# A change to a kernel

A Trainium2 kernel in raw Bass. Each change is traced through the code before it is run; then its result is given, and at the end why.

## The inputs

From the reference program:

~~~python
D_MODEL = 1024
BATCH = 1
SEQ = 512
DEPTH = 2
DEC_BATCH = 8
DEC_SEQ = 16
PAST_LEN = 512
CHUNK = 64
N_AB = (DEPTH + 1) // 2
N_ATT = DEPTH // 2
D_A = D_MODEL // 2
HEAD_A = 64
H_A = D_A // HEAD_A
DECAY_LORA = 64
AAA_LORA = 64
GATE_LORA = 128
A_COLS = 3 * D_A + DECAY_LORA + AAA_LORA + GATE_LORA
LNX_EPS = 64e-5
D_B = D_MODEL - D_A
GROUP_CH = 16
N_GROUPS = D_B // GROUP_CH
P_STATE = 64
AB_COLS = A_COLS + D_B
HEAD_DIM = 64
N_HEADS = D_MODEL // HEAD_DIM
N_KV = 4
GQ = N_HEADS // N_KV
WINDOW = 128
WIN_CHUNKS = WINDOW // CHUNK
WIN_BUF = min(WINDOW, PAST_LEN)
QKV_COLS = (N_HEADS + 2 * N_KV) * HEAD_DIM
SCALE = HEAD_DIM ** -0.5
D_FF = 4 * D_MODEL
RMS_EPS = 1e-6
kernel_name = 'hybrid_rwkv7_s5_swa_stream_step'
~~~

The reference program's inputs, by name, type and shape:

~~~text
x_prompt: float32 [1, 512, 1024]
x_sample: float32 [8, 16, 1024]
state_rwkv: float32 [1, 8, 8, 64, 64]
state_shift: float32 [1, 8, 1792]
state_ssm_re: float32 [1, 8, 32, 64]
state_ssm_im: float32 [1, 8, 32, 64]
cache_k: float32 [1, 8, 128, 4, 64]
cache_v: float32 [1, 8, 128, 4, 64]
norm_mix: float32 [2, 1024]
norm_ffn: float32 [2, 1024]
ab_w_in: float32 [1, 1024, 2304]
ab_mu: float32 [1, 1792]
rwkv_w0: float32 [1, 512]
rwkv_w2: float32 [1, 64, 512]
rwkv_a0: float32 [1, 512]
rwkv_a2: float32 [1, 64, 512]
rwkv_g2: float32 [1, 128, 512]
rwkv_k_k: float32 [1, 512]
rwkv_k_a: float32 [1, 512]
rwkv_r_k: float32 [1, 8, 64]
rwkv_lnx_w: float32 [1, 512]
rwkv_lnx_b: float32 [1, 512]
s5_lam_re: float32 [1, 32, 64]
s5_lam_im: float32 [1, 32, 64]
s5_log_dt: float32 [1, 32]
s5_b_re: float32 [1, 32, 64, 16]
s5_b_im: float32 [1, 32, 64, 16]
s5_c_re: float32 [1, 32, 16, 64]
s5_c_im: float32 [1, 32, 16, 64]
s5_d: float32 [1, 512]
s5_w_glu: float32 [1, 512, 512]
ab_w_out: float32 [1, 1024, 1024]
att_w_qkv: float32 [1, 1024, 1536]
att_q_norm: float32 [1, 64]
att_k_norm: float32 [1, 64]
att_sinks: float32 [1, 16]
att_w_out: float32 [1, 1024, 1024]
ffn_w1: float32 [2, 1024, 4096]
ffn_w2: float32 [2, 4096, 1024]
~~~

## The kernel

This version passes the check below. Parts that the changes do not touch are left out, as marked.

~~~python
from contextlib import ExitStack
import concourse.bass as bass
from concourse import mybir
F32 = mybir.dt.float32
F32R = mybir.dt.float32r
ALU = mybir.AluOpType
ACT = mybir.ActivationFunctionType
AX = mybir.AxisListType
P = 128
D = 1024
KT = D // P
NP_TOK, NB, ST = 512, 8, 16
# ... lines 13 to 15 left out
A_TILES = 14
# ... lines 17 to 23 left out
SLOT = 2048
# ... lines 25 to 35 left out
N_IN, N_OUT, N_FF, N_QKV = 9, 4, 4, 6
MLP = 2 * FF_GROUPS * N_FF
SLOTS = N_IN + N_OUT + MLP + N_QKV + N_OUT + MLP
# ... lines 39 to 60 left out
def hybrid_step(nc, xT, w, prm, cst, shift, w2a2, g2, wglu, bc5, h05, s0, ckT, cv, cko, cvo,
                y, o_shift, o_srw, o_prw, o_s5p, o_s5s, o_kv, o_ck, o_cv):
    with ExitStack() as ctx:
# ... lines 64 to 67 left out
        WR = sb("WR", [P, 2, SLOT])
# ... lines 69 to 89 left out
        WH = sb("WH", [P, 2, SLOT], F32R)
        WL = sb("WL", [P, 2, SLOT], F32R)
# ... lines 92 to 99 left out
        with ExitStack() as c3:
# ... lines 101 to 138 left out
            WG = WR[:, 0].rearrange("p (k c) -> p k c", k=4)
# ... lines 140 to 184 left out
        def w_block(r, low, b):
            if b < 4:
                return (WL if low else WH)[:, r, b * BLK:(b + 1) * BLK]
# ... lines 188 to 232 left out
        w_in = [sem("w_in0"), sem("w_in1")]
        w_split = sem("w_split")
        wh_in = [sem("wh_in0"), sem("wh_in1")]
        unit_done = sem("unit_done")
# ... lines 237 to 286 left out
        AO = N_IN + N_OUT + MLP + N_QKV
# ... lines 288 to 297 left out
        for name, n in [("in", N_IN), ("out", N_OUT)] + mlp_stages[0] + [("qkv", N_QKV), ("ao", N_OUT)] + mlp_stages[1]:
# ... lines 299 to 347 left out
            n = len(GROUPS[g])
            return PS[:, BANK[g]:BANK[g] + 2, at:at + 64 * n].rearrange("p c (i k) -> p i c k", k=64)
        def wa_bank(p, low):
            return 4 if p == 0 else 6
        LN_AT = 272
        def kk_at(p):
            return 0 if p == 0 else 256
        def kk_back_bank(p):
            return 4 if p == 0 else 6
        def bonus_bank(p):
            return 2 if p == 0 else 6
        def ln_bank(p):
            return 4 if p == NPAIR - 1 else 6
        def active(l):
            return [g for g in range(3) if LEVELS[g] > l]
        def lvn(p, l, g):
            return p * LV_PAIR + sum(len(active(m)) for m in range(l)) + active(l).index(g)
        @block.sync
        def _(sp):
            sp.dma_start(PR[:, :], prm).then_inc(params_in, 16)
            sp.dma_start(X[:, 0], xT[:, 0]).then_inc(x_in[0], 16)
            sp.dma_start(WR[:, 0], w[0]).then_inc(w_in[0], 16)
            for k in range(1, KT):
                sp.dma_start(X[:, k], xT[:, k]).then_inc(x_in[k], 16)
            sp.dma_start(CS[:, 0:2 * P], cst[:, 0:2 * P]).then_inc(ones_in, 16)
            sp.dma_start(WR[:, 1], w[1]).then_inc(w_in[1], 16)
            sp.dma_start(CS[:, 2 * P:C_RST], cst[:, 2 * P:C_RST]).then_inc(cst_in, 16)
            def load(i):
                for r in range(2):
                    sp.wait_ge(w_split, 4 * i + (2 * r - 2))
                    sp.dma_start(WR[:, r], w[bass.ds(2 * i + r, 1)].rearrange("a p c -> p (a c)")).then_inc(w_in[r], 16)
            def load_in(n):
                sp.wait_ge(w_split, 2 * n - 2)
                sp.dma_start(WR[:, n % 2], w[n]).then_inc(w_in[n % 2], 16)
            def toeplitz(j5):
                sp.wait_ge(gs5_evac, j5 + 1)
                sp.dma_start(GD[j5], GS5).then_inc(gd_out, 16)
                sp.wait_ge(gd_out, 16 * (j5 + 1))
                if j5 > 0:
                    sp.wait_ge(y5_done, j5)
                rows = GD[j5].rearrange("(g c) x -> c g x", c=16)
                for n in range(L5):
                    sp.dma_start(TOE[16 * (7 - n):16 * (8 - n), :, 16 * n:P], rows[:, :, 0:P - 16 * n]).then_inc(toe_in, 16)
            load_in(2)
            load_in(3)
            load_in(4)
            load_in(5)
            toeplitz(0)
            load_in(6)
            load_in(7)
            toeplitz(1)
            toeplitz(2)
            load_in(8)
            toeplitz(3)
            load_in(9)
            sp.wait_ge(w_split, 2 * N_IN)
            sp.dma_start(WG, wglu).then_inc(glu_w_in, 16)
            for a in range(4):
                sp.wait_ge(g_out, a + 1)
                sp.dma_start(YD[a], UC[:, a].rearrange("p g c -> p (g c)")).then_inc(yd_out, 16)
                sp.wait_ge(yd_out, 16 * (a + 1))
            for a in range(4):
                rows = YD[a].rearrange("(t c) (g n) -> g c t n", c=16, g=8)
                for g in range(8):
                    sp.dma_start(UF[16 * g:16 * g + 16, a], rows[g]).then_inc(y_relayout[a], 16)
            for k in range(KT):
                if k != 4:
                    sp.dma_start(X[:, k], xT[:, k]).then_inc(x_in[k], 16)
            sp.wait_ge(glu_done, 8)
            sp.wait_ge(cs_ready, NPAIR)
            sp.dma_start(X[:, 4], xT[:, 4]).then_inc(x_in[4], 16)
            sp.dma_start(WR[:, 0], w[N_IN + 1]).then_inc(w_in[0], 16)
            sp.wait_ge(w_split, 2 * N_IN + 2)
            sp.dma_start(WR[:, 1], w[N_IN + 2]).then_inc(w_in[1], 16)
            with sp.Fori((N_IN + 3) // 2, SLOTS // 2) as i:
                load(i)
            if SLOTS % 2:
                sp.wait_ge(w_split, 2 * (SLOTS - 2))
                sp.dma_start(WR[:, 0], w[SLOTS - 1]).then_inc(w_in[0], 16)
        @block.gpsimd
        def _(pool):
            def wslot(i):
                return w[i] if isinstance(i, int) else w[bass.ds(i, 1)].rearrange("a p c -> p (a c)")
            def split(r, k, reused):
                if reused:
                    pool.wait_ge(unit_done, 4 * k + (2 * r - 2))
                pool.dma_start(WH[:, r], wslot(2 * k + r)).then_inc(wh_in[r], 16)
                pool.wait_ge(w_in[r], 16 * k + 16)
                pool.wait_ge(wh_in[r], 16 * k + 16)
                nc.gpsimd.tensor_tensor(WL[:, r], WR[:, r], WH[:, r].bitcast(F32), ALU.subtract).then_inc(w_split, 2)
            def split_down(l, g, i):
                slot = stages[f"dn{l}0"][0] + i
                r, k = slot % 2, slot // 2
                pool.wait_ge(unit_done, 16 * g + 2 * (slot - 1))
                pool.dma_start(WH[:, r, 0:3 * BLK], w[bass.ds(8 * g + slot, 1), :, 0:3 * BLK].rearrange("a p c -> p (a c)")
                               ).then_inc(wh_in[r], 16)
                pool.wait_ge(w_in[r], 64 * g + (16 * k + 16))
                pool.wait_ge(wh_in[r], 64 * g + (16 * k + 16))
                pool.wait_ge(sums_ready, sums(l, g, SUMS_AT[1][2] if i == 0 else SUMS_AT[i][3]))
                for b in (A11, A12, A22):
                    cols = slice(b * BLK, (b + 1) * BLK)
                    last = nc.gpsimd.tensor_tensor(WL[:, r, cols], WR[:, r, cols], WH[:, r, cols].bitcast(F32), ALU.subtract)
                last.then_inc(w_split, 2)
            def split_up(l, g, i):
                slot = stages[f"up{l}0"][0] + i
                r, k = slot % 2, slot // 2
                pool.wait_ge(unit_done, 16 * g + 2 * (slot - 1))
                pool.dma_start(WH[:, r], w[bass.ds(8 * g + slot, 1)].rearrange("a p c -> p (a c)")).then_inc(wh_in[r], 16)
                pool.wait_ge(w_in[r], 64 * g + (16 * k + 16))
                pool.wait_ge(wh_in[r], 64 * g + (16 * k + 16))
                nc.gpsimd.tensor_tensor(WL[:, r], WR[:, r], WH[:, r].bitcast(F32), ALU.subtract).then_inc(w_split, 2)
            def mlp(l):
                with pool.Fori(0, FF_GROUPS) as g:
                    for i in range(N_FF):
                        split_up(l, g, i)
                    for i in range(N_FF):
                        split_down(l, g, i)
            o = sequencer(pool, pool_seq)
            gt, M, A, S_ = nc.gpsimd.tensor_tensor, ALU.mult, ALU.add, ALU.subtract
            def mix(tile, dst):
                zp = Z[:, tile, 1 + NP_TOK:ZW].rearrange("p (b t) -> p b t", b=NB)
                ds_ = dst[:, NP_TOK:T].rearrange("p (b t) -> p b t", b=NB)
                gt(dst[:, 0:NP_TOK], Z[:, tile, 0:NP_TOK], Z[:, tile, 1:1 + NP_TOK], S_)
                o(gt(ds_, zp[:, :, 0:ST], zp[:, :, 1:1 + ST], S_))
                o(gt(dst, dst, prm_col("mu", tile).broadcast_to((P, T)), M))
                gt(dst[:, 0:NP_TOK], dst[:, 0:NP_TOK], Z[:, tile, 1:1 + NP_TOK], A)
                return gt(ds_, ds_, zp[:, :, 1:1 + ST], A)
            def masked(a, src):
                four = (P, 4, 2, 64)
                return gt(TM3[:, a].rearrange("p b (h k) -> p b h k", h=2), src.unsqueeze(1).broadcast_to(four),
                          ROWM.unsqueeze(2).unsqueeze(3).broadcast_to(four), M).then_inc(um_ready, 1)
            def rwkv():
                pool.wait_ge(mixed, 3)
                mix(0, RKV[:, 0]).then_inc(r_mixed, 1)
                pool.wait_ge(unit_done, 2 * N_IN)
                nc.gpsimd.memset(SG[:, 0], 0.0).then_inc(rwkv_zeros, 1)
                for p in range(NPAIR):
                    pool.wait_ge(tr_done, 5 * p + 5)
                    pool.wait_ge(tok_ready, 5 * p + 1)
                    masked(0, TOK[:, 4, 0].rearrange("p (h k) -> p h k", h=2))
                    masked(2, TOK[:, 4, 2].rearrange("p (h k) -> p h k", h=2))
                    pool.wait_ge(au_ready, 3 * p + 1)
                    masked(1, AU[:, 4, :, 1])
            pool.dma_start(WH[:, 0], w[0]).then_inc(wh_in[0], 16)
            pool.wait_ge(wh_in[0], 16)
# ... lines 493 to 502 stand in the diff
            pool.wait_ge(ab_out, NPAIR - 1)
            for i in range(N_IN, N_IN + N_OUT):
                split(i % 2, i // 2, True)
            mlp(0)
            for i in range(AO - N_QKV, AO + N_OUT):
                split(i % 2, i // 2, True)
            mlp(1)
        @block.tensor
        def _(pe):
            mm, tr = nc.tensor.matmul, nc.tensor.transpose
            def norm(L):
                if L == 0:
                    pe.wait_ge(ones_in, 16)
                pe.wait_ge(sq_added, (KT - 1) * (L + 1))
                for h in range(2):
                    last = mm(PS[:, 4 + h, 0:HALF], ONES, SC[:, 3, h * HALF:(h + 1) * HALF], start=True, stop=True)
                last.then_inc(norm_sum, 1)
            def xn_wait(n):
                def wait(k):
                    pe.wait_ge(xn_hi, n * KT + k + 1)
                    pe.wait_ge(xn_lo, n * KT + k + 1)
                return wait
            def slot_as_ready(name, xh, xl, kt, wait, order, L=None):
                s0 = stages[name][0]
                if name == "in":
                    pe.wait_ge(wh_in[0], 16)
                else:
                    pe.wait_ge(w_split, 2 * s0 + 2)
                wh = WH[:, s0 % 2].rearrange("p (k c) -> p k c", k=kt)
                wl = WL[:, s0 % 2].rearrange("p (k c) -> p k c", k=kt)
                if s0 > 0:
                    pe.wait_ge(unit_evac, 2 * s0 - (2 if name == "qkv" else 0))
                for n, k in enumerate(order):
                    wait(n)
                    if name == "in" and n == 1:
                        pe.wait_ge(w_split, 2)
                        for j in range(2):
                            for h in range(2):
                                mm(PS[:, 2 * j + h, 0:HALF], wl[:, order[0], j * P:(j + 1) * P],
                                   xh[:, order[0], h * HALF:(h + 1) * HALF], start=False, stop=False)
                    for j in range(2):
                        for h in (range(2) if kt == KT else [j]):
                            out = PS[:, 2 * j + (h if kt == KT else 0), 0:HALF]
                            cols = slice(h * HALF, (h + 1) * HALF)
                            wc = slice(j * P, (j + 1) * P) if kt == KT else slice(0, P)
                            mm(out, wh[:, k, wc], xh[:, k, cols], start=(n == 0), stop=False)
                            mm(out, wh[:, k, wc], xl[:, k, cols], start=False, stop=False)
                            if name != "in" or n > 0:
                                last = mm(out, wl[:, k, wc], xh[:, k, cols], start=False, stop=(n == kt - 1))
                        if n == kt - 1:
                            last.then_inc(unit_done, 1)
                    if L is not None and n == (KT - 1 if L == 0 else 2):
                        norm(L)
            def slot(name, i, u, xh, xl, kt, first=None, between=None):
                s0 = stages[name][0]
                par = (s0 + u) % 2
                pe.wait_ge(w_split, 2 * i + 2 * (s0 + 1))
                wh = WH[:, par].rearrange("p (k c) -> p k c", k=kt)
                wl = WL[:, par].rearrange("p (k c) -> p k c", k=kt)
                for j in range(2):
                    bank = first[j] if first else 2 * j
                    if name == "in" and i == 2:
                        pe.wait_ge(unit_evac, j + 1)
                    elif bank < 4:
                        pe.wait_ge(unit_evac, 2 * i + (2 * s0 + j - 1))
                    if bank == 4:
                        pe.wait_ge(rms_ready, 1)
                    for h in (range(2) if kt == KT else [j]):
                        out = PS[:, bank + (h if kt == KT else 0), 0:HALF]
                        cols = slice(h * HALF, (h + 1) * HALF)
                        wc = slice(j * P, (j + 1) * P) if kt == KT else slice(0, P)
                        for k in range(kt):
                            mm(out, wh[:, k, wc], xh[:, k, cols], start=(k == 0), stop=False)
                            mm(out, wh[:, k, wc], xl[:, k, cols], start=False, stop=False)
                            last = mm(out, wl[:, k, wc], xh[:, k, cols], start=False, stop=(k == kt - 1))
                            if h == 1 and k == kt - 1 and between:
                                last.then_inc(unit_done, 1)
                            if between:
                                between(48 * j + 24 * h + 3 * k + 3)
                    if not between:
                        last.then_inc(unit_done, 1)
            def stage(name, xh, xl, kt, wait=None, order=None, L=None):
                if wait:
                    slot_as_ready(name, xh, xl, kt, wait, order or range(kt), L)
                    slot(name, 1, 1, xh, xl, kt)
                with pe.Fori(1 if wait else 0, stages[name][1] // 2) as i:
                    for u in range(2):
                        slot(name, 2 * i + u, u, xh, xl, kt)
            def s5_transposes(j5):
# ... lines 592 to 720 left out
            def bonus(p):
# ... lines 722 to 724 left out
                else:
                    pe.wait_ge(unit_evac, 2 * N_IN)
# ... lines 727 to 899 left out
            def front(p):
# ... lines 901 to 910 left out
                if p == 0:
                    pe.wait_ge(unit_evac, 2 * N_IN - 1)
# ... lines 913 to 1110 left out
            def ao_part(j, ks):
                s0 = stages["ao"][0]
                wh = WH[:, s0 % 2].rearrange("p (k c) -> p k c", k=KT)
                wl = WL[:, s0 % 2].rearrange("p (k c) -> p k c", k=KT)
                wc = slice(j * P, (j + 1) * P)
                for k in ks:
# ... lines 1117 to 1122 left out
                    if k == KT - 1:
                        last.then_inc(unit_done, 1)
            def qkv_attention():
# ... lines 1126 to 1131 left out
                pe.wait_ge(w_split, 2 * AO + 2)
# ... lines 1133 to 1158 left out
                with pe.Fori(1, N_OUT // 2) as i:
                    for u in range(2):
                        slot("ao", 2 * i + u, u, XHB, XLB, KT)
            def up_slot(l, g, i):
                at = stages[f"up{l}0"][0] + i
                wh, wl = [x[:, at % 2].rearrange("p (k c) -> p k c", k=KT) for x in (WH, WL)]
                pe.wait_ge(w_split, 16 * g + 2 * (at + 1))
                for j in range(2):
# ... lines 1167 to 1182 left out
                    last.then_inc(unit_done, 1)
            def down_slot(l, g, s):
# ... lines 1185 to 1206 left out
                pe.wait_ge(w_split, 16 * g + 2 * (at + 1))
# ... lines 1208 to 1215 left out
                for n in range(P6 if s == 0 else P1, 7):
# ... lines 1217 to 1220 left out
                    if n == P7:
                        last.then_inc(unit_done, 2)
                    else:
                        last.then_inc(product_done, 1)
            def mlp(l, n):
# ... lines 1226 to 1231 left out
                with pe.Fori(1, FF_GROUPS) as g:
# ... lines 1233 to 1238 left out
            for i in range(2, N_IN):
# ... lines 1240 to 1250 left out
        def _(act):
# ... lines 1252 to 1576 left out
            def mlp(l, n):
                with act.Fori(0, n) as g:
# ... lines 1579 to 1627 left out
            def qkv_attention():
# ... lines 1629 to 1644 left out
                for q in range(UNITS + 1):
# ... lines 1646 to 1660 left out
                    if q == 15:
                        act.wait_ge(unit_done, end_unit("qkv"))
# ... lines 1663 to 1689 left out
        def _(dve):
# ... lines 1691 to 1693 left out
            M, A, S_ = ALU.mult, ALU.add, ALU.subtract
# ... lines 1695 to 1698 left out
            def norm_low(L, n, k):
# ... lines 1700 to 1703 left out
                stt(xl[:, k], X[:, k], prm_col("g", 8 * L + k), xh[:, k].bitcast(F32), M, S_).then_inc(xn_lo, 1)
# ... lines 1705 to 1708 left out
            def evac_in(u):
                dve.wait_ge(unit_done, u + 1)
# ... lines 1711 to 1735 left out
            def cmul(outs, a, b, tmp):
# ... lines 1737 to 1740 left out
                for r_out, i_out, pick in outs:
                    tt(r_out, pick(tmp[0]), pick(tmp[1]), S_)
# ... lines 1743 to 1781 left out
            def s5_inputs():
# ... lines 1783 to 1794 left out
                o(tt(s[14], s[14], s[15], S_))
# ... lines 1796 to 1818 left out
            def s5_powers(j5):
# ... lines 1820 to 1831 left out
                tt(m1t[0], t[0], t[1], S_)
                tt(m1t[1], t[2], t[3], A).then_inc(m1t_ready, 1)
                dve.wait_ge(m1t_ready, j5 + 1)
            def s5_outs(j5):
# ... lines 1836 to 1847 left out
                tt(CL(j5)[:, 0].rearrange("p j t c -> p (j t c)"), TM[:, 0, 0:n], TM[:, 1, 0:n], S_)
                stt(CL(j5)[:, 1].rearrange("p j t c -> p (j t c)"), TM[:, 2, 0:n], -1.0, TM[:, 3, 0:n], M, S_).then_inc(cl_ready, 1)
# ... lines 1850 to 1856 left out
            def s5_samples(j5):
# ... lines 1858 to 1862 left out
                for h in range(2):
                    tt(a, HB[:, :, h, pr], p8[0], M)
                    o(tt(b, HB[:, :, h, pr], p8[1], M))
                    tt(a[:, 0], a[:, 0], b[:, 1], S_)
# ... lines 1867 to 1871 left out
            def s5_states(j5):
# ... lines 1873 to 1881 left out
                o(tt(a[:, 1], a[:, 1], b[:, 0], S_))
# ... lines 1883 to 1890 left out
                for ri, op in ((0, S_), (1, A)):
# ... lines 1892 to 1895 left out
            def mix(tile, dst):
                zp = Z[:, tile, 1 + NP_TOK:ZW].rearrange("p (b t) -> p b t", b=NB)
                ds_ = dst[:, NP_TOK:T].rearrange("p (b t) -> p b t", b=NB)
                tt(dst[:, 0:NP_TOK], Z[:, tile, 0:NP_TOK], Z[:, tile, 1:1 + NP_TOK], S_)
                o(tt(ds_, zp[:, :, 0:ST], zp[:, :, 1:1 + ST], S_))
# ... lines 1901 to 1920 left out
            def gelu_arg(j5):
                dve.wait_ge(g_sq, j5 + 1)
                gq = GQ.rearrange("p i j c -> p i (j c)")
                stt(gq, gq, 1.0, PS[:, 6:8, 0:4 * NC5], A, M).then_inc(g_arg, 1)
            def gelu_out(j5):
                dve.wait_ge(g_tanh, j5 + 1)
                stt(UC[:, j5].rearrange("p (i j) c -> p i (j c)", i=2), GT.rearrange("p i j c -> p i (j c)"), 1.0,
                    PS[:, 6:8, 0:4 * NC5], A, M).then_inc(g_out, 1)
            def glu(j):
                dve.wait_ge(glu_tanh, 2 * j + 2)
                stt(GO[j], GO[j], 1.0, UF[:, j].rearrange("p t c -> p (t c)"), A, M).then_inc(glu_out, 1)
            def decay_sums(p):
                T1, T2, T3 = [TP[:, a] for a in range(3)]
                if p > 0:
                    dve.wait_ge(bk_ready, 2 * p)
                    dve.wait_ge(rate_ready, p)
                else:
                    dve.wait_ge(wa_act, 1)
                    dve.wait_ge(rst_in, 16)
                    o(ts(T1, T3, 1.0, -0.5 * EXPM05, A, M))
                o(v.tensor_tensor_scan(T2, RST, T1, 0.0, M, A))
                tt(T1, T2, T1, S_).then_inc(cs_ready, 1)
            def rates(p):
                K, T4 = RKV[:, 1], TP[:, 3]
                dve.wait_ge(mixed, 2 * p + 3)
                dve.wait_ge(wa_act, 2 * p + 2)
                dve.wait_ge(kk_sq, p + 1)
                if p == 0:
                    dve.wait_ge(r_mixed, 1)
                ts(KAPPA(p), K, prm_col("k_k", p), None, M)
                o(ts(BETA, T4, -1.0, OM[:, A_TILES + p:A_TILES + p + 1], A, M))
                o(stt(K, BETA, 1.0, K, A, M))
            def bonus_terms(p):
                dve.wait_ge(r_mixed, p + 1)
                stt(BO[p % 3], RKV[:, 0], prm_col("r_k", p), RKV[:, 1], M, M).then_inc(bonus_in, 1)
            def kk_inverse(p):
                dve.wait_ge(kk_norm, p + 1)
                o(ts(KN[:, 0:10], KN[:, 0:10], 1e-12, None, ALU.max))
                o(v.reciprocal(KN[:, 0:10], KN[:, 0:10]))
                v.tensor_copy(TP[:, 4].rearrange("p (a c) -> p a c", c=64),
                              KN[:, 0:10].unsqueeze(2).broadcast_to((P, 10, 64))).then_inc(kk_inv, 1)
            def kk_scale(p):
                T4, T5, bank = TP[:, 3], TP[:, 4], kk_back_bank(p)
                dve.wait_ge(kk_spread, p + 1)
                o(tt(T5, PS[:, bank:bank + 2, :].rearrange("p a c -> p (a c)")[:, 0:T], KAPPA(p), M))
                stt(T4, T4, 1.0, T5, A, M).then_inc(b_ready, 1)
            def beta_kappa(p):
                dve.wait_ge(b_ready, p + 1)
                dve.wait_ge(decay_exp, p + 1)
                stt(BETA, TP[:, 3], 0.5, TP[:, 1], M, M).then_inc(bk_ready, 1)
                tt(KAPPA(p), RKV[:, 1], TP[:, 1], M).then_inc(bk_ready, 1)
            def reads_in(p):
                T1, T3, T5 = TP[:, 0], TP[:, 2], TP[:, 4]
                if p == 0:
                    dve.wait_ge(rwkv_zeros, 1)
                dve.wait_ge(decay_exp, p + 1)
                five = lambda ap: ap.rearrange("p (a t) -> p a t", a=5)
                stt(ARS[p % 2][:, :, 0], five(T5), -1.0, five(T1), M, M)
                o(tt(ARS[p % 2][:, :, 1], five(RKV[:, 0]), five(T3), M))
                v.tensor_copy(PEND[:, p % 2, 0:NCH], T3[:, CH - 1:NP_TOK:CH])
                v.tensor_copy(PEND[:, p % 2, NCH:NCH + NB], T3[:, NP_TOK + ST - 1:T:ST]).then_inc(feat_ready, 1)
            def bonus(p):
                dve.wait_ge(bonus_sum, p + 1)
                tt(h2(BO[p % 3]), halves(bonus_bank(p)), h2(RKV[:, 2]), M).then_inc(bonus_ready, 1)
            def finish_1(p):
                dve.wait_ge(oo_done, p + 1)
                dve.wait_ge(o0_ready, p + 1)
                tt(h2(LO(p)), halves(6), h2(O0), A).then_inc(o_ready, 1)
            def finish_3(p):
                dve.wait_ge(ln_sd, p + 1)
                o(v.reciprocal(KN[:, 10:20], KN[:, 10:20]))
                v.tensor_copy(LS.rearrange("p (a c) -> p a c", c=64),
                              KN[:, 10:20].unsqueeze(2).broadcast_to((P, 10, 64))).then_inc(ln_inv, 1)
            def finish_4(p):
                dve.wait_ge(ln_spread, p + 1)
                tt(LC(p), LC(p), PS[:, ln_bank(p):ln_bank(p) + 2, :].rearrange("p a c -> p (a c)")[:, 0:T],
                   M).then_inc(ln_scaled, 1)
                dve.wait_ge(ln_scaled, p + 1)
                dve.wait_ge(bo_ready, p + 1)
                o(stt(LC(p), LC(p), prm_col("lnw", p), BO[p % 3], M, A))
# ... lines 2001 to 2006 stand in the diff
                v.memset(TOE[:, :, :], 0.0)
                o(v.memset(BBP[:, :, :, :], 0.0))
                next(tables)
                rstd(0)
                next(tables)
                next(tables)
# ... lines 2013 to 2018 stand in the diff
                evac_in(3)
# ... lines 2020 to 2036 stand in the diff
                o(v.memset(RHO[:, :, 0:1], 0.0))
                evac_in(8)
                s5_states(0)
# ... lines 2040 to 2045 stand in the diff
                evac_in(10)
# ... lines 2047 to 2052 stand in the diff
                gelu_arg(1)
                evac_in(13)
                s5_states(2)
# ... lines 2056 to 2061 stand in the diff
                gelu_arg(2)
                gelu_out(2)
                mix_first()
                dve.wait_ge(unit_evac, 2 * N_IN - 2)
                last_columns(0, 10)
                decay_sums(0)
                evac_in(16)
                rates(0)
                bonus_terms(0)
                evac_in(17)
                dve.wait_ge(unit_evac, 2 * N_IN)
                last_columns(10, A_TILES)
                kk_inverse(0)
                kk_scale(0)
                beta_kappa(0)
                reads_in(0)
                bonus(0)
                gelu_arg(3)
                gelu_out(3)
            def tile_gm(p, g):
                n = len(GROUPS[g])
                dve.wait_ge(gram_done, 3 * p + g + 1)
                mask = cstt(C_PS if g < 2 else C_SS)
                dst = GM[:, 1024 * g:1024 * g + 512 * n]
                if n == 2:
                    shape = (P, 8, P)
                    src = PS[:, BANK[g]:BANK[g] + 2, :].rearrange("p h (a c) -> p (h a) c", c=P)
                    dst, mask = dst.rearrange("p (a c) -> p a c", c=P), mask.unsqueeze(1).broadcast_to(shape)
                else:
                    shape = (P, 2, 2, P)
                    src = PS[:, BANK[g]:BANK[g] + 2, 0:256].rearrange("p h (a c) -> p h a c", c=P)
                    dst = dst.rearrange("p (h a c) -> p h a c", h=2, c=P)
                    mask = mask.unsqueeze(1).unsqueeze(1).broadcast_to(shape)
                o(tt(dst, src, mask, M))
                ba = GM[:, 1024 * g:1024 * g + 512 * n].rearrange("p (h i a k) -> p h i a k", h=2, a=4, k=64)[:, :, :, 0]
                tt(ba, ba, I64.unsqueeze(1).unsqueeze(1).broadcast_to((P, 2, n, 64)), A).then_inc(gm_ready, 1)
            def tile_first(p, g):
                n = len(GROUPS[g])
                dve.wait_ge(lv_done, 3 * p + g + 1)
                tv = TT[:, 512 * g:512 * g + 256 * n].rearrange("p (i a h k) -> p a i h k", a=2, h=2, k=64)
                three = (P, n, 2, 64)
                tt(tv[:, 0], PS[:, BANK[g], 0:P * n].rearrange("p (i h k) -> p i h k", h=2, k=64),
                   half_mask(C_L1).unsqueeze(1).unsqueeze(1).broadcast_to(three), M)
                tt(tv[:, 1], PS[:, BANK[g]:BANK[g] + 2, 256:256 + 64 * n].rearrange("p h (i k) -> p i h k", k=64),
                   half_mask(C_U1).unsqueeze(1).unsqueeze(1).broadcast_to(three), M).then_inc(tt_first, 1)
            def level_x(p, l):
                for g in active(l):
                    n = len(GROUPS[g])
                    dve.wait_ge(lx_done, lvn(p, l, g) + 1)
                    tt(XM[:, 256 * g:256 * g + P * n].rearrange("p (i h k) -> p i h k", h=2, k=64),
                       PS[:, BANK[g]:BANK[g] + 2, 0:64 * n].rearrange("p h (i k) -> p i h k", k=64),
                       half_mask(C_LV + 64 * l).unsqueeze(1).unsqueeze(1).broadcast_to((P, n, 2, 64)), M).then_inc(xm_ready, 1)
            def tile_rt(p, g):
                t0, n = GROUPS[g][0], len(GROUPS[g])
                return tt(group_tokens(RT(p), g), group_banks(g, 0),
                          ARS[p % 2][:, t0:t0 + n, 1].rearrange("p i (c k) -> p i c k", c=2), A)
            def tile_gh(p, g):
                ch, n = 4 * g, len(GROUPS[g])
                four = (P, n, 2, 64)
                dve.wait_ge(gh_done, 2 * p + g + 1)
                gh, gg = [GH[:, a, ch:ch + 4].rearrange("p (i c) k -> p i c k", c=2) for a in (1, 0)]
                pend = PEND[:, p % 2, ch:ch + 4].rearrange("p (i c) -> p i c", c=2).unsqueeze(3).broadcast_to(four)
                last = tt(gh, group_banks(g, 384), pend, M)
                if g == 0:
                    o(last)
                    v.tensor_copy(SG[:, 1], GH[:, 1, 0]).then_inc(st_ready, 1)
                tt(gg, group_banks(g, 256), I64.unsqueeze(1).unsqueeze(1).broadcast_to(four), A)
                tile_rt(p, g).then_inc(gh_ready, 1)
            def sample_rt(p):
                dve.wait_ge(gs_done, 2 * p + 1)
                tile_rt(p, 2)
                tt(GS[:, 0].rearrange("p (c b) k -> p c b k", c=2), PS[:, 4:6, 256:512].rearrange("p c (b k) -> p c b k", b=4),
                   I64.unsqueeze(1).unsqueeze(1).broadcast_to((P, 2, 4, 64)), A).then_inc(gs_ready, 1)
            def sample_hs(p):
                dve.wait_ge(gs_done, 2 * p + 2)
                four = (P, 2, 4, 64)
                pend = PEND[:, p % 2, NCH:NCH + NB].rearrange("p (c b) -> p c b", c=2).unsqueeze(3).broadcast_to(four)
                tt(GS[:, 1].rearrange("p (c b) k -> p c b k", c=2),
                   PS[:, 4:6, 0:256].rearrange("p c (b k) -> p c b k", b=4), pend, M).then_inc(gs_ready, 1)
            def sample_state(p):
# ... lines 2142 to 2227 left out
            def ab_low(k):
                dve.wait_ge(xn_hi, KT + AB_ORDER.index(k) + 1)
                if k < 4:
                    tt(XLB[:, k], Z[:, k, 0:T], XHB[:, k].bitcast(F32), S_).then_inc(xn_lo, 1)
                else:
                    hi = XHB[:, k].bitcast(F32)
                    stt(prompt_cols(XLB[:, k]), GO5[k - 4][:, :, 0:NCP], 0.25, prompt_cols(hi), M, S_)
                    for h in range(2):
                        last = stt(sample_cols(XLB[:, k], h), GO5[k - 4][:, :, NCP + h * NB:NCP + (h + 1) * NB], 0.25,
                                   sample_cols(hi, h), M, S_)
                    last.then_inc(xn_lo, 1)
            def add_tiles(name, L):
                dve.wait_ge(unit_evac, unit0(name))
                for k in range(KT):
                    u = unit0(name) + k
                    dve.wait_ge(unit_done, u + 1)
# ... lines 2244 to 2250 left out
            def chain_sums(l, g, s):
                at = stages[f"dn{l}0"][0] + s
                r = at % 2
                raw = [WR[:, r, b * BLK:(b + 1) * BLK] for b in range(4)]
                if s >= 2:
                    dve.wait_ge(unit_done, 16 * g + 2 * (at - 1))
                dve.wait_ge(w_in[r], 64 * g + (16 * (at // 2) + 16))
                tt(sum_block(r, S1), raw[3], raw[2], A).then_inc(sums_ready, 1)
                dve.wait_ge(sums_ready, sums(l, g, SUMS_AT[s][0]))
                tt(sum_block(r, S2), sum_block(r, S1), raw[0], S_).then_inc(sums_ready, 1)
                dve.wait_ge(sums_ready, sums(l, g, SUMS_AT[s][1]))
                tt(sum_block(r, S4), raw[1], sum_block(r, S2), S_).then_inc(sums_ready, 1)
            def third_sum(l, g, s):
                at = stages[f"dn{l}0"][0] + s
                r = at % 2
                dve.wait_ge(unit_done, 16 * g + 2 * (at - 1))
                tt(sum_block(r, S3), WR[:, r, 0:BLK], WR[:, r, 3 * BLK:4 * BLK], S_).then_inc(sums_ready, 1)
            def sums_low(l, g, s, ns):
                r = (stages[f"dn{l}0"][0] + s) % 2
                for n in ns:
                    dve.wait_ge(h_hi, his(l, g, SUMS_HI[s][n]))
                    b = SUMS[n]
                    last = tt(w_block(r, 1, b), sum_block(r, b), w_block(r, 0, b).bitcast(F32), S_)
                last.then_inc(h_lo, 1)
            def up_pair(l, g, i):
# ... lines 2276 to 2279 left out
                def evacuate(j):
                    dve.wait_ge(unit_done, 16 * g + (u + j + 1))
                    stt(h2(SC[:, j]), halves(bank + 2 * j), 0.0, h2(RSTD), ALU.max, M).then_inc(unit_evac, 1)
                def low(src, b, n, hi):
                    dve.wait_ge(h_hi, his(l, g, hi))
                    out, high = [h_part(a, i, b, n).rearrange("p (a t) -> p a t", a=n) for a in (1, 0)]
                    return tt(out, src, high.bitcast(F32), S_)
# ... lines 2287 to 2291 left out
                tt(t1, b12, b11, S_).then_inc(sums_ready, 1)
# ... lines 2293 to 2302 left out
                tt(t3, b22, b12, S_).then_inc(sums_ready, 1)
                tt(t2, b22, t1, S_).then_inc(sums_ready, 1)
                dve.wait_ge(sums_ready, sums(l, g, UNIT_SUMS[i][1] + 2))
                tt(t4, t2, b21, S_).then_inc(sums_ready, 1)
# ... lines 2307 to 2313 left out
            def add_products(l, g, s, L=None):
                u = unit0(f"dn{l}0") + 2 * s
                quarters = X[:, 2 * s:2 * s + 2].rearrange("p k (h t) -> p (k h) t", h=2)
                def add(n, to, count):
                    if n < P7:
                        dve.wait_ge(product_done, done(l, g, 6 * s + n + 1))
                    else:
                        dve.wait_ge(unit_done, 16 * g + (u + 2))
# ... lines 2322 to 2358 left out
            def mlp(l, n):
                with dve.Fori(0, n) as g:
# ... lines 2361 to 2376 left out
            def qkv_evac(j):
                u0, tile = unit0("qkv"), QKV_TILES[j]
                dve.wait_ge(unit_done, u0 + j + 1)
# ... lines 2380 to 2389 left out
            def new_keys(kv):
                if kv == 2:
                    dve.wait_ge(sc_done, KV_UNITS)
                if kv == 3:
                    dve.wait_ge(unit_done, end_unit("qkv"))
# ... lines 2395 to 2411 left out
            def less_max(i):
# ... lines 2413 to 2425 left out
                tt(sm[2], sm[1], sink, S_).then_inc(sm_sub, 1)
# ... lines 2427 to 2432 left out
            def out_low(i):
# ... lines 2434 to 2436 left out
                tt(dst, ps, hi.bitcast(F32), S_).then_inc(o_lo, 1)
            def qkv_attention():
                dve.wait_ge(unit_done, unit0("qkv"))
# ... lines 2440 to 2485 left out
            for k in range(KT):
                norm_low(0, 0, k)
                if k == 0:
                    dve.wait_ge(w_in[0], 16)
                    dve.wait_ge(wh_in[0], 16)
                    tt(WL[:, 0], WR[:, 0], WH[:, 0].bitcast(F32), S_).then_inc(w_split, 2)
# ... lines 2492 to 2525 left out
def kernel(**inputs):
# ... lines 2527 to 2541 left out
    w_in = up(np.concatenate([w_ab[:, :A_TILES * P], w_ab[:, A_TILES * P + order]], axis=1))[[6, 7, 8, 0, 2, 4, 1, 3, 5]]
    slots = [w_in, up(x["ab_w_out"][0][np.concatenate([np.arange(512), 512 + order])])]
# ... lines 2544 to 2602 left out
~~~

## The check

Each version is built for the chip and then run in the instruction-level simulator with its race detector on. The run must end, and the outputs must be finite and agree with the reference within bounds. A version can fail by a data race, a semaphore race, a deadlock, NaN or inf, wrong values, a read of memory that it has not written, or a refusal by the build. The simulator fills memory that was never written with NaN and refuses most reads of bytes that still belong to an earlier tile.

## Change 1, to the kernel above

~~~diff
--- before.py
+++ after.py
@@ -493,10 +493,9 @@
             pool.wait_ge(w_split, 2)
             split(1, 0, False)
             pool.wait_ge(cst_in, 16)
-            with pool.Fori(1, N_IN // 2) as i:
-                for r in range(2):
-                    split(r, i, True)
-            split(0, N_IN // 2, True)
+            for i in range(2, N_IN):
+                pool.wait_ge(unit_done, 2 * i - 2)
+                pool.dma_start(WH[:, i % 2], w[i]).then_inc(wh_in[i % 2], 16)
             rwkv()
             pool.wait_ge(gh_done, 2 * NPAIR)
             pool.wait_ge(ro_done, NPAIR)
@@ -2001,6 +2000,11 @@
             def finish_5(p):
                 dve.wait_ge(ln_sum, 3 * p + 3)
                 tt(Z[:, p, 0:T].rearrange("p (h t) -> p h t", h=2), halves(ln_bank(p)), h2(LC(p)), M).then_inc(ab_out, 1)
+            def low_parts(i):
+                r, k = i % 2, i // 2
+                dve.wait_ge(w_in[r], 16 * k + 16)
+                dve.wait_ge(wh_in[r], 16 * k + 16)
+                tt(WL[:, r], WR[:, r], WH[:, r].bitcast(F32), S_).then_inc(w_split, 2)
             def in_stage(steps):
                 tables, inputs, turns = steps, s5_inputs(), s5_turns()
                 dve.wait_ge(xn_lo, KT)
@@ -2013,6 +2017,7 @@
                 evac_in(0)
                 next(turns)
                 next(tables)
+                low_parts(2)
                 evac_in(1)
                 evac_in(2)
                 next(inputs)
@@ -2020,17 +2025,20 @@
                 next(inputs)
                 evac_in(4)
                 next(turns)
+                low_parts(3)
                 next(turns)
                 next(turns)
                 s5_powers(0)
                 evac_in(5)
                 s5_outs(0)
+                low_parts(4)
                 evac_in(6)
                 next(turns)
                 next(turns)
                 evac_in(7)
                 s5_powers(1)
                 s5_kernel(0)
+                low_parts(5)
                 next(turns)
                 dve.wait_ge(ud_out[1], 16)
                 o(v.memset(HS[:, :, :, 0:1], 0.0))
@@ -2040,6 +2048,7 @@
                 s5_outs(1)
                 s5_powers(2)
                 evac_in(9)
+                low_parts(6)
                 s5_kernel(1)
                 gelu_arg(0)
                 gelu_out(0)
@@ -2047,6 +2056,7 @@
                 s5_states(1)
                 evac_in(11)
                 s5_powers(3)
+                low_parts(7)
                 evac_in(12)
                 s5_outs(2)
                 s5_kernel(2)
@@ -2056,6 +2066,7 @@
                 evac_in(14)
                 gelu_out(1)
                 s5_outs(3)
+                low_parts(8)
                 s5_kernel(3)
                 s5_states(3)
                 evac_in(15)
~~~

### Trace

1. Inventory of the hunks.
 - Pool, hunk 1: the loop of `split` for slots 2 to 8 becomes seven `dma_start`s into WH[i%2], each after `unit_done >= 2*i-2`, incrementing `wh_in[i%2]`.
 - DVE, hunk 2: new `low_parts(i)` waits for `w_in[r]` and `wh_in[r]` at 16k+16, writes WL[:, r] and adds 2 to `w_split`.
 - DVE, later hunks: low_parts(2) goes after evac_in(0), (3) after evac_in(4), (4) after evac_in(5), (5) after evac_in(7), (6) after evac_in(9), (7) after evac_in(11), (8) after evac_in(14) and s5_outs(3).

2. Is the new operation legal? `tt(WL[:, r], WR[:, r], WH[:, r].bitcast(F32), S_)` has the form of the DVE line for slot 0, `tt(WL[:, 0], WR[:, 0], WH[:, 0].bitcast(F32), S_)`. All three operands are SBUF, start at partition 0 and are 2048 wide. `w[i]` with an integer is what `wslot` returned, and the casting DMA remains on the gpsimd queue. No new buffer appears. Nothing to refuse.

3. Is WH safe? Old wait: 4k+2r-2, which is 2i-2. Slot 2 waits for 2, slot 5 for 8, slot 8 for 14. Each slot makes two units, so 2i-2 means slots 0 to i-2 are finished on PE, including slot i-2, which used the same half. PE began that slot only after its `w_split`, so the subtraction that read WH is also past, provided the `w_split` counts mean the right slots.

4. Is WL safe? low_parts(i) has no `unit_done` wait of its own. Its `wh_in[r] >= 16k+16` needs the DMA that Pool issued after `unit_done >= 2i-2`. Slot 2: wh_in[0] 32 after unit_done 2. Slot 8: wh_in[0] 80 after unit_done 14. PE's reads of WL[r] for slot i-2 are therefore past, through the DMA.

5. Is WR safe? `load_in(n)` waits for `w_split >= 2n-2`: slot 2 for 2, slot 3 for 4, slot 8 for 14. The intended meaning is that slots 0 to n-2 have been subtracted. WG into WR[0] waits for 18, which includes low_parts(8). This depends on the order of increments, taken up in step 7.

6. Can DVE block itself?
 - evac_in(4) needs unit 4 (slot 2), hence w_split 6, and low_parts(2) precedes it. low_parts(3) needs unit_done 4 and load_in(3), already available.
 - evac_in(6) needs slot 3 at w_split 8, after low_parts(3). low_parts(4) needs unit_done 6, met at evac_in(5).
 - low_parts(5) needs unit_done 8, met at evac_in(7). low_parts(6) needs 10, met at evac_in(9), and load_in(6) behind toeplitz(0), whose `gs5_evac >= 1` belongs with s5_kernel(0), earlier on DVE.
 - low_parts(7) needs 12, met at evac_in(11). low_parts(8) needs 14, and load_in(8) behind toeplitz(2): gs5_evac 3 and y5_done 2. s5_kernel(2) and gelu_out(1) precede it on DVE.
 The PE order between slots 6 and 8 is left out, but the printed lines show no cycle.

7. Who increments `w_split`, and in what order? Before: DVE for slot 0, then Pool for every later one. Pool's `pool.wait_ge(w_split, 2)` orders the first two. After: DVE slot 0 (to 2), Pool slot 1 (to 4), DVE slot 2 (to 6), then DVE.
 Question: does anything make Pool's slot 1 increment land before DVE's slot 2 increment?
 low_parts(2) waits for w_in[0] 32 and wh_in[0] 32. w_in[0] 32 comes from load_in(2), which waits only for w_split 2, supplied by DVE's slot 0. wh_in[0] 32 comes from Pool's DMA, which waits for unit_done 2. Both those units are slot 0, and PE waits for `w_split, 2` there; its wait for 4 comes afterwards in `slot(name, 1, 1, ...)`. evac_in(0) gives only unit_done 1. None of these needs 4.

8. The only remaining link is Pool's program order: the subtraction for slot 1, the waits for `cst_in` and `unit_done`, then the DMA. The subtraction's completion is not waited for by Pool. The Trainium skill's GPSIMD page states that an instruction's completion gates what waits on its semaphore and does not hold back the next Pool instruction; the PSUM page says that the sequencer waits only for earlier instructions to be dispatched. The DMA into WH[0] touches nothing the slot 1 subtraction uses, and no wait or drain on Pool holds it until that subtraction has completed. Program order is not a completion order here.

9. Consequence with values. w_split is 2 after slot 0. If low_parts(2) finishes before Pool's slot 1, it becomes 4 with WL[1] incomplete. PE's wait for 4, `pe.wait_ge(w_split, 2 * i + 2 * (s0 + 1))` at i=1, and SP's wait for 4 in load_in(3) are then met by the wrong increment; PE would read an unfinished WL[1] and SP would overwrite WR[1] under Pool's read. In likely timing Pool finishes first, since low_parts(2) also waits for a full DMA and runs a long subtraction. The ordering is nevertheless absent.

10. The other handovers. DVE slot 8 (18) to Pool slot 9 (20): `pool.wait_ge(unit_done, 2 * N_IN)` in `rwkv` needs all nine slots, so 18 has been reached. `wh_in` increments are spaced by unit_done, which follows the previous slot's wait. Pool's `mix` still waits for `mixed` 3. From low_parts(3) to low_parts(8), all increments are on DVE, in a FIFO engine.

11. Weighing. Buffers and deadlock checks close on the printed lines. The unclosed place is `w_split` at 4, where two engines' increments are joined only by Pool issue order. Values would probably come out right in the simulated timing, so the first report expected is from the race detector on the semaphore; the data races on WR[1] and WL[1] are consequences of it. A pass remains possible if the detector takes Pool issue order as completion order.

Verdict before the run: it fails with a semaphore race (chance of passing: 42 in 100).

### Result

The version failed with a semaphore race.

~~~text
SemaphoreRace: DVE (I-11713) increments semaphore 114:w_split from 4 to 6 and is not ordered after SP (I-68)'s wait for it >= 4, which can be met by Pool (I-224) (incremented it to 4) and also by this update: on hardware the wait may pass after either.
~~~

## Trying a fix

Steps 7 and 8 found this: DVE I-11713 is `low_parts(2)` taking `w_split` from 4 to 6, Pool I-224 is slot 1's subtraction, and SP I-68 is the wait for 4 in `load_in(3)`. DVE must wait for both counted increments before adding its own.

~~~diff
--- before.py
+++ after.py
@@ -2002,4 +2002,5 @@
                 tt(Z[:, p, 0:T].rearrange("p (h t) -> p h t", h=2), halves(ln_bank(p)), h2(LC(p)), M).then_inc(ab_out, 1)
             def low_parts(i):
+                dve.wait_ge(w_split, 2 * i)
                 r, k = i % 2, i // 2
                 dve.wait_ge(w_in[r], 16 * k + 16)
~~~

At `low_parts(2)` a count of 4 needs DVE's slot 0 and Pool's slot 1, so the increment to 6 follows both. Later calls wait for 6 to 16, which DVE has already supplied. Pool's slot 1 needs only 2 and its loads, so no cycle forms. Slot 9 stays behind `unit_done` 18. The remaining risk is a hidden fault or a cycle through PE's left-out order of slots and S5 work. Chance of passing: 88 in 100.

The patched version passed the check.

The pass confirms the forecast. `dve.wait_ge(w_split, 2 * i)` cures the fault, in a simulated run and not on a chip. Only its first use, for 4, is needed. "DVE must wait for both counted increments" is too strict: increments ordered after every wait for 4 would be safe too. "which DVE has already supplied" leaves out the 2 from Pool. Given up is the overlap of Pool's slot 1 subtraction with `low_parts(2)`. No other printed handover needs mending.

## Why change 1 failed

A wait for a count is safe from a later increment that is ordered after the wait, or after the increments that the wait counted. The rule behind the message is that an increment of the same size, ordered after neither, can meet the wait in place of the intended one.

Before the change Pool made the increments for slots 1 to 8 itself, all behind `pool.wait_ge(w_split, 2)`, so only the handover from slot 0 crossed engines, and that one had its wait.

On a chip, `low_parts(2)` also follows a later Pool DMA; whether it ever overtakes is not run and unclear.

The trace in hindsight. Steps 7 and 8 decided it. Recounted: 2i−2 is 2 for slot 2 and 14 for slot 8; `wh_in[0]` reaches 80 at slot 8; PE's slot 1 and SP's `load_in(3)` both wait for `w_split` 4; `rwkv` waits for `unit_done` 18. One reason in step 3 does not hold for slot 0: PE starts that slot on `wh_in[0]` and waits for `w_split, 2` only at `n == 1`. Its units still finish after that wait, so the step's conclusion stands. The result settles the doubt in step 11: the detector does not take Pool's issue order as ordering the increment. Step 6 leaned on left-out bodies for `gs5_evac` and `y5_done`; the patched version's pass shows no deadlock there. The damage to WL[1] and WR[1] in step 9 was not seen in a run; in the patched version Pool's subtraction of slot 1 completes before DVE's of slot 2 begins.

To carry over. When part of a chain of increments on one counting semaphore moves to another engine, check at each handover that the new engine's increment is ordered, directly or through others, after the completion of the old engine's last one, or else after every wait that counts on the old engine's increments.
